# A change to a kernel

A Trainium2 kernel in raw Bass for eight cores. Each change is traced through the code before it is run; then its result is given, and at the end why.

## The reference

~~~python
import jax, jax.numpy as jnp
from jax import lax
import numpy as np
D_MODEL = 1024
BATCH = 8
SEQ = 2048
DEPTH = 2
DEC_BATCH = 128
DEC_SEQ = 4
PAST_LEN = 16384
PAGE_SIZE = 128
N_META = 16
GLA_HEADS = 4
GLA_DK = D_MODEL // 2
GLA_DV = D_MODEL
GLA_DKH = GLA_DK // GLA_HEADS
GLA_DVH = GLA_DV // GLA_HEADS
GATE_RANK = 16
GATE_TAU = 16.0
GLA_CHUNK = 64
POOL_WIDTH = D_MODEL // 2
POOL_WINDOWS = (2, 4, 8, 16)
POOL_GROUPS = len(POOL_WINDOWS)
POOL_GW = POOL_WIDTH // POOL_GROUPS
POOL_BUF = max(POOL_WINDOWS) - 1
N_BRANCH = 2
EPS = 1e-6
IN_SIZES = (GLA_DK, GLA_DK, GLA_DV, GLA_DV, POOL_WIDTH, POOL_WIDTH, GATE_RANK, N_BRANCH * D_MODEL)
IN_OFFSETS = tuple(int(o) for o in np.cumsum(IN_SIZES)[:-1])
IN_COLS = int(sum(IN_SIZES))
kernel_name = "gla_pool_hybrid_step"
def rmsnorm(x, g):
    xf = x.astype(jnp.float32)
    y = xf * lax.rsqrt(jnp.mean(xf * xf, axis=-1, keepdims=True) + EPS)
    return (y * g.astype(jnp.float32)).astype(x.dtype)
def gla_chunk_step(S, chunk):
    q, k, v, la = chunk
    qf = q.astype(jnp.float32)
    kf = k.astype(jnp.float32)
    vf = v.astype(jnp.float32)
    b = jnp.cumsum(la, axis=2)
    C = q.shape[2]
    causal = jnp.tril(jnp.ones((C, C), dtype=bool))
    diff = b[:, :, :, None, :] - b[:, :, None, :, :]
    decay = jnp.exp(jnp.where(causal[None, None, :, :, None], diff, -jnp.inf))
    A = jnp.einsum('bhid,bhjd,bhijd->bhij', qf, kf, decay)
    o = jnp.einsum('bhij,bhjv->bhiv', A, vf) + jnp.einsum('bhid,bhdv->bhiv', qf * jnp.exp(b), S)
    bC = b[:, :, -1:, :]
    kd = kf * jnp.exp(bC - b)
    S_new = jnp.exp(bC[:, :, 0, :])[..., None] * S + jnp.einsum('bhjd,bhjv->bhdv', kd, vf)
    return S_new, o
def gla_scan(q, k, v, la, S0, chunk):
    B, L, H, _ = q.shape
    DV = v.shape[-1]
    n = L // chunk
    def to_chunks(t):
        return t.reshape(B, n, chunk, H, t.shape[-1]).transpose(1, 0, 3, 2, 4)
    S, o = lax.scan(gla_chunk_step, S0.astype(jnp.float32),
                    (to_chunks(q), to_chunks(k), to_chunks(v), to_chunks(la)))
    o = o.transpose(1, 0, 3, 2, 4).reshape(B, L, H, DV)
    return o, S
def pool_mix(u_ext, n_prev, pos0, w_pool, scale):
    B, T, C = u_ext.shape
    L = T - n_prev
    uf = u_ext.astype(jnp.float32)
    cs = jnp.concatenate([jnp.zeros((B, 1, C), jnp.float32), jnp.cumsum(uf, axis=1)], axis=1)
    idx = n_prev + np.arange(L)
    pos = pos0 + np.arange(L)
    hi = cs[:, idx + 1]
    u_new = uf[:, n_prev:]
    outs = []
    for g, w in enumerate(POOL_WINDOWS):
        sl = slice(g * POOL_GW, (g + 1) * POOL_GW)
        lo = cs[:, np.maximum(idx + 1 - w, 0), sl]
        cnt = jnp.asarray(np.minimum(w, pos + 1), jnp.float32)[None, :, None]
        z = (hi[..., sl] - lo) / cnt - u_new[..., sl]
        outs.append(jnp.einsum('blc,cd->bld', z, w_pool[g].astype(jnp.float32)))
    return jnp.concatenate(outs, axis=-1) * scale.astype(jnp.float32)
def run_layer(h, prompt, S0, buf, norm_g, w_in, w_alpha, b_alpha, gla_gain, w_a,
              pool_w, pool_scale, w_b, b_merge, w_out):
    B, L, _ = h.shape
    dt = h.dtype
    xn = rmsnorm(h, norm_g)
    z = xn @ w_in
    q, k, v, ga, u, gb, alow, mg = jnp.split(z, IN_OFFSETS, axis=-1)
    q = q.reshape(B, L, GLA_HEADS, GLA_DKH) * (GLA_DKH ** -0.5)
    k = k.reshape(B, L, GLA_HEADS, GLA_DKH)
    v = v.reshape(B, L, GLA_HEADS, GLA_DVH)
    la = jax.nn.log_sigmoid(alow.astype(jnp.float32) @ w_alpha.astype(jnp.float32)
                            + b_alpha.astype(jnp.float32)) / GATE_TAU
    la = la.reshape(B, L, GLA_HEADS, GLA_DKH)
    if prompt:
        S_meta = jnp.zeros((B, GLA_HEADS, GLA_DKH, GLA_DVH), jnp.float32)
        o_m, S1 = gla_scan(q[:, :N_META], k[:, :N_META], v[:, :N_META], la[:, :N_META], S_meta, N_META)
        o_r, S_new = gla_scan(q[:, N_META:], k[:, N_META:], v[:, N_META:], la[:, N_META:], S1, GLA_CHUNK)
        o = jnp.concatenate([o_m, o_r], axis=1)
        y_pool = pool_mix(u, 0, 0, pool_w, pool_scale)
        buf_new = u[:, -POOL_BUF:]
    else:
        o, S_new = gla_scan(q, k, v, la, S0, L)
        u_ext = jnp.concatenate([buf.astype(u.dtype), u], axis=1)
        y_pool = pool_mix(u_ext, POOL_BUF, PAST_LEN, pool_w, pool_scale)
        buf_new = u_ext[:, -POOL_BUF:]
    o = o * lax.rsqrt(jnp.mean(o * o, axis=-1, keepdims=True) + EPS)
    o = o * gla_gain.astype(jnp.float32).reshape(GLA_HEADS, GLA_DVH)
    o = o.reshape(B, L, GLA_DV) * jax.nn.silu(ga.astype(jnp.float32))
    ya = o.astype(dt) @ w_a
    yb = (y_pool * jax.nn.silu(gb.astype(jnp.float32))).astype(dt) @ w_b
    gates = jax.nn.sigmoid(mg.astype(jnp.float32) + b_merge.astype(jnp.float32))
    s_a, s_b = jnp.split(gates, N_BRANCH, axis=-1)
    merged = (s_a * ya.astype(jnp.float32) + s_b * yb.astype(jnp.float32)).astype(dt)
    return h + merged @ w_out, S_new, buf_new
def setup_inputs(seed: int = 0) -> dict:
    key = jax.random.key(seed)
    ks = jax.random.split(key, 18)
    f32 = jnp.float32
    nrm = lambda k, s, sc: jax.random.normal(k, s, f32) * sc
    return {
        "x_prompt": nrm(ks[0], (BATCH, SEQ, D_MODEL), 1.0),
        "x_sample": nrm(ks[1], (DEC_BATCH, DEC_SEQ, D_MODEL), 1.0),
        "state_gla": nrm(ks[2], (DEPTH, DEC_BATCH, GLA_HEADS, GLA_DKH, GLA_DVH), 1.0),
        "state_pool": nrm(ks[3], (DEPTH, DEC_BATCH, POOL_BUF, POOL_WIDTH), 1.0),
        "meta_tokens": nrm(ks[4], (N_META, D_MODEL), 1.0),
        "norm_g": 1.0 + nrm(ks[5], (DEPTH, D_MODEL), 0.02),
        "w_in": nrm(ks[6], (DEPTH, D_MODEL, IN_COLS), D_MODEL ** -0.5),
        "w_alpha": nrm(ks[7], (DEPTH, GATE_RANK, GLA_DK), GATE_RANK ** -0.5),
        "b_alpha": 2.0 + nrm(ks[8], (DEPTH, GLA_DK), 0.5),
        "gla_gain": 1.0 + nrm(ks[9], (DEPTH, GLA_DV), 0.02),
        "w_a": nrm(ks[10], (DEPTH, GLA_DV, D_MODEL), GLA_DV ** -0.5),
        "pool_w": nrm(ks[11], (DEPTH, POOL_GROUPS, POOL_GW, POOL_GW), POOL_GW ** -0.5),
        "pool_scale": 1.0 + nrm(ks[12], (DEPTH, POOL_WIDTH), 0.02),
        "w_b": nrm(ks[13], (DEPTH, POOL_WIDTH, D_MODEL), POOL_WIDTH ** -0.5),
        "b_merge": nrm(ks[14], (DEPTH, N_BRANCH * D_MODEL), 0.02),
        "w_out": nrm(ks[15], (DEPTH, D_MODEL, D_MODEL), D_MODEL ** -0.5),
        "final_norm_g": 1.0 + nrm(ks[16], (D_MODEL,), 0.02),
    }
def reference(x_prompt, x_sample, state_gla, state_pool, meta_tokens, norm_g, w_in, w_alpha,
              b_alpha, gla_gain, w_a, pool_w, pool_scale, w_b, b_merge, w_out, final_norm_g):
    B = x_prompt.shape[0]
    meta = jnp.broadcast_to(meta_tokens[None].astype(x_prompt.dtype), (B, N_META, D_MODEL))
    hp = jnp.concatenate([meta, x_prompt], axis=1)
    hs = x_sample
    sg_p, sp_p, sg_s, sp_s = [], [], [], []
    for l in range(DEPTH):
        lw = (norm_g[l], w_in[l], w_alpha[l], b_alpha[l], gla_gain[l], w_a[l],
              pool_w[l], pool_scale[l], w_b[l], b_merge[l], w_out[l])
        hp, S_p, buf_p = run_layer(hp, True, None, None, *lw)
        hs, S_s, buf_s = run_layer(hs, False, state_gla[l], state_pool[l], *lw)
        sg_p.append(S_p)
        sp_p.append(buf_p)
        sg_s.append(S_s)
        sp_s.append(buf_s)
    y_prompt = rmsnorm(hp[:, N_META:], final_norm_g)
    y_sample = rmsnorm(hs, final_norm_g)
    return (y_prompt, y_sample, jnp.stack(sg_p), jnp.stack(sp_p), jnp.stack(sg_s), jnp.stack(sp_s))
~~~

## The kernel

This version passes the check below. Parts that the changes do not touch are left out, as marked.

~~~python
import contextlib
import numpy as np
import concourse.bass as bass
import concourse.mybir as mybir
from concourse.bass_utils import run_bass_kernel_spmd
F32 = mybir.dt.float32
BF16 = mybir.dt.bfloat16
AF = mybir.ActivationFunctionType
ALU = mybir.AluOpType
D = 1024
NL = 2
SEQ = 2048
# ... lines 13 to 15 left out
NS = NSS * TS
NMETA = 16
NM = NS + NMETA
NT = SEQ // 128 + 1
T = NM + SEQ
EPS = 1e-6
WIN = (2, 4, 8, 16)
C_Q, C_K, C_V, C_GA, C_U, C_GB, C_AL, C_MG = 0, 512, 1024, 2048, 3072, 3584, 4096, 4112
CHT = ((0, 1, 2, 3), (4, 5, 6), (7, 8, 9), (10, 11, 12), (13, 14, 15, 16))
NCH = len(CHT)
def t_off(t):
    return 0 if t == 0 else NM + (t - 1) * 128
def t_len(t):
    return NM if t == 0 else 128
# ... lines 30 to 40 stand in the diff
CF_CAUS = 128
CF_MASKM = 256
CF_INVCNT = CF_MASKM + NM
CF_ROWMASK = CF_INVCNT + 64
CF_SPLIT = CF_ROWMASK + 17
# ... lines 46 to 52 stand in the diff
    ENGS = ("pe", "act", "dve", "pool", "sp")
    debug_tags = False
    def __init__(self):
        self.ops = []
# ... lines 57 to 74 left out
    def add(self, eng, fn, r=(), w=(), dma=False, after=(), cost=300.0, lat=150.0, attach=False, tset=None):
# ... lines 76 to 116 left out
        self.ops.append(dict(eng=eng, fn=fn, deps=deps, dma=dma, token=None, cost=float(cost), lat=float(lat),
                             tag=tag, dk=dk if self.debug_tags else None, ctx=getattr(self, "ctx", None),
                             attach=attach, tset=tset))
        return i
    def list_schedule(self):
# ... lines 122 to 126 left out
        for i, op in enumerate(ops):
            for d, kind in op["deps"].items():
# ... lines 129 to 131 left out
                succ[d].append((i, soft))
                npred[i] += 1
        ready_t = [0.0] * n
        done_t = [0.0] * n
        start_t = [0.0] * n
        engs = list(self.ENGS)
# ... lines 138 to 144 stand in the diff
                heapq.heappush(pend[ops[i]["eng"]], (0.0, i))
        nsched = 0
        order = []
        last_on = {}
        while nsched < n:
            best = None
            for e in engs:
                T = free_t[e]
                while pend[e] and pend[e][0][0] <= T:
                    heapq.heappush(avail[e], heapq.heappop(pend[e])[1])
                if avail[e]:
                    st_, idx = T, avail[e][0]
                elif pend[e]:
                    st_, idx = pend[e][0]
# ... lines 159 to 162 left out
            st_, idx, e = best
# ... lines 164 to 169 left out
            if self.debug_tags:
                cd = None
                for d_ in op["deps"]:
                    if cd is None or done_t[d_] > done_t[cd]:
                        cd = d_
                op["st"] = st_
                op["crit"] = cd if (cd is not None and done_t[cd] >= st_ - 1e-6) else ("eng", last_on.get(e))
                last_on[e] = idx
# ... lines 178 to 186 stand in the diff
                    cur_set[0] = op["tset"]
                    cst += 1280.0
                free_t[e] = st_ + cst
                done_t[idx] = st_ + cst + op["lat"]
            order.append(idx)
            nsched += 1
            for j, soft in succ[idx]:
# ... lines 194 to 254 left out
    def emit(self, nc):
        self.finalize()
        ops = self.ops
        with contextlib.ExitStack() as st:
            sems = {}
            for e in self.ENGS:
                sems[("eng", e)] = st.enter_context(nc.semaphore("s_" + e))
            for k in range(N_SP_SEMS):
                sems[("dma", "sp", k)] = st.enter_context(nc.semaphore("dsp_%d" % k))
            for k in range(N_POOL_SEMS):
                sems[("dma", "pool", k)] = st.enter_context(nc.semaphore("dpl_%d" % k))
            block = st.enter_context(nc.Block())
            def run_engine(ename, eng):
                seen = {}
                for op in ops:
# ... lines 270 to 285 left out
                    if op["token"] is not None:
                        sk, val = op["token"]
                        inst.then_inc(sems[sk], 16 if op["dma"] else 1)
# ... lines 289 to 294 left out
            def _(e):
                run_engine("pe", e)
            @block.scalar
            def _(e):
                run_engine("act", e)
            @block.vector
            def _(e):
                run_engine("dve", e)
            @block.gpsimd
            def _(e):
                run_engine("pool", e)
            @block.sync
            def _(e):
                run_engine("sp", e)
def make_consts():
# ... lines 310 to 321 left out
    inv = np.zeros((4, NMETA), np.float32)
    for g, w in enumerate(WIN):
        for p in range(NMETA):
            inv[g, p] = 1.0 / min(w, p + 1)
# ... lines 326 to 332 stand in the diff
    nc = bass.Bass("TRN2", target_bir_lowering=False)
    def din(name, shape, dt=F32):
        return nc.dram_tensor(name, list(shape), dt, kind="ExternalInput").ap()
    def dout(name, shape, dt=F32):
        return nc.dram_tensor(name, list(shape), dt, kind="ExternalOutput").ap()
    xp = din("xp", [SEQ, D])
# ... lines 339 to 356 left out
    with contextlib.ExitStack() as st:
        def sb(name, shape, dt):
            return st.enter_context(nc.sbuf_tensor("sb_" + name, list(shape), dt))
        XN = sb("XN", [128, 8 * T], BF16)
        OT = sb("OT", [128, 8 * T], BF16)
        YP = sb("YP", [128, 4 * T], BF16)
        MB = sb("MB", [128, 4 * T], F32)
        RG = sb("RG", [128, RING * 512], BF16)
        class Region:
# ... lines 366 to 368 left out
            def take(self, n, dt=F32, at=None):
                nb = n * (4 if dt == F32 else 2)
                o = self.pos if at is None else at
                end = (o + nb + 255) // 256 * 256
                assert end <= self.size, (self.name, end)
                self.pos = end
                ap = self.t[:, o // 4:(o + nb) // 4]
                if dt != F32:
                    ap = ap.bitcast(dt)
                return ap, ["%s%d" % (self.name, g) for g in range(o // 256, end // 256)]
        X = Region("X", 25600)
        Y = Region("Y", 20480)
        ident_f = sb("ident_f", [128, 128], F32)
        ident_bf = sb("ident_bf", [128, 128], BF16)
        mask = sb("mask", [128, 128], BF16)
        maskm = sb("maskm", [128, NM], BF16)
        rm0 = sb("rm0", [128, C_LEN[0]], BF16)
# ... lines 386 to 396 stand in the diff
        rst = sb("rst", [128, 24], F32)
        ebc = sb("ebc", [128, 8], F32)
        ebcm = sb("ebcm", [128, 34], F32)
        gst = sb("gst", [128, 24], F32)
# ... lines 401 to 411 stand in the diff
        on, on_k = X.take(1024, BF16)
# ... lines 413 to 428 stand in the diff
        ob_pos = [0] * NCH
        def ob(c, n, name, dt=F32):
            o = 8 * C_OFF[c] + 2 * C_LEN[c] + ob_pos[c]
            nb = 2 * n if dt == F32 else n
            ob_pos[c] += (nb + 15) // 16 * 16
            assert ob_pos[c] <= 6 * C_LEN[c]
            ap = OT[:, o:o + nb]
# ... lines 436 to 445 left out
        am, am_k = sA[:, 0:NSS * 19], sA_k
        bm, bm_k = sB[:, 0:NSS * 19], sB_k
        sptok, sptok_k = ob(3, 1024, "sptok")
        zT = [ob(4, 512, "zT%d" % i, BF16) for i in range(2)]
# ... lines 450 to 463 stand in the diff
        hbx = {t: X.take(1024, at=(t - 4) * 4096) for t in range(4, 8)}
        banks = [st.enter_context(nc.psum_tensor("bank%d" % i, [128, 512], F32)) for i in range(8)]
        for i in range(8):
            S.exclusive.add("B%d" % i)
        bpos = {"P": 0, "G": 0}
        pools = {"P": (0, 1, 2, 3), "G": (4, 5, 6, 7)}
        def bank(p):
            ids = pools[p]
            i = ids[bpos[p] % len(ids)]
            bpos[p] += 1
            S.bank_gen[i] = S.bank_gen.get(i, 0) + 1
            return banks[i], "B%d@%d" % (i, S.bank_gen[i])
        def bfv(b):
            return b[:, 0:512].bitcast(BF16)
# ... lines 478 to 482 left out
        def mm(out, lhsT, rhs, start, stop, r, w, sgc=False):
            N = fsz(rhs)
            c = max(N, 128 if N > 8 else 64) / 2.4 + 3.0
            if lhsT.dtype == F32:
                c *= 4.0
            return S.add("pe", lambda e: e.matmul(out, lhsT=lhsT, rhs=rhs, start=start, stop=stop,
                                                  skip_group_check=sgc), r=r, w=w, cost=c, lat=300.0, attach=True)
        def tr(out, in_, ident, r, w):
            c = 58.0 if in_.dtype != F32 else 200.0
            return S.add("pe", lambda e: e.transpose(out, in_, ident), r=r, w=w, cost=c, lat=300.0, attach=True)
        def act(out, in_, func, r, w, bias=None, scale=None, accum_out=None):
# ... lines 494 to 506 left out
        def ecost(eng, n_, f=1.0):
# ... lines 508 to 510 left out
        def tt(eng, out, in0, in1, op, r, w, cost=None):
            return S.add(eng, lambda e: e.tensor_tensor(out=out, in0=in0, in1=in1, op=op), r=r, w=w,
                         cost=cost or ecost(eng, fsz(out)), lat=150.0)
        def ts(eng, out, in0, s1, r, w, s2=None, op0=ALU.mult, op1=None):
            c = ecost(eng, fsz(out), 0.62)
            if op1 is None:
                return S.add(eng, lambda e: e.tensor_scalar(out=out, in0=in0, scalar1=s1, scalar2=None, op0=op0),
                             r=r, w=w, cost=c, lat=150.0)
            return S.add(eng, lambda e: e.tensor_scalar(out=out, in0=in0, scalar1=s1, scalar2=s2, op0=op0, op1=op1),
                         r=r, w=w, cost=c, lat=150.0)
        def stt(out, in0, scalar, in1, op0, op1, r, w):
            return S.add("dve", lambda e: e.scalar_tensor_tensor(out=out, in0=in0, scalar=scalar, in1=in1, op0=op0,
                                                                 op1=op1), r=r, w=w, cost=ecost("dve", fsz(out)),
                         lat=150.0)
        def cp(eng, out, in_, r, w):
            if eng == "act":
                return act(out, in_, AF.Copy, r, w)
            return S.add(eng, lambda e: e.tensor_copy(out=out, in_=in_), r=r, w=w,
                         cost=ecost(eng, fsz(out), 0.7 if eng == "dve" else 1.0), lat=150.0)
        def memset(eng, ap, val, w, r=()):
            return S.add(eng, lambda e: e.memset(ap, val), r=r, w=w, cost=ecost(eng, fsz(ap)))
        def dma(out, in_, r, w, eng="sp", after=(), **kw):
            nb = 1
            for d_ in list(out.shape):
                nb *= int(d_)
# ... lines 536 to 545 stand in the diff
        def xn_tile(t, kc):
            c = CHUNK_OF[t]
            o = 8 * C_OFF[c] + kc * C_LEN[c] + t_off(t) - C_OFF[c]
            return XN[:, o:o + t_len(t)]
        def xn_keys(c):
            return ["xn%d" % t for t in CHT[c]]
# ... lines 552 to 554 left out
        def b_keys(c, h):
            return ["mb%d_%d" % (c, 2 * h), "mb%d_%d" % (c, 2 * h + 1)]
# ... lines 557 to 568 left out
        wdma = []
        def wload(l, src, width, at, cells=0, after=()):
            n_ = max(cells, (width + 511) // 512)
            assert at + n_ <= RING
            ks = ["R%d" % i for i in range(at, at + n_)]
            ap = RG[:, at * 512:(at + n_) * 512]
            wdma.append(dma(ap[:, 0:width], wpk[l][:, src:src + width], r=[], w=ks, eng="pool", after=after,
                            max_dma_last_dim=4096))
            return ap, ks
        def proj(dst, wcell, wk, c, bk, kcs=8, w0=0, m=128):
# ... lines 579 to 586 stand in the diff
        memset("dve", rmp[:, :], 1.0, w=["rm"])
        memset("dve", rmp[:, :].rearrange("p (a b) -> p a b", b=128)[:, :, 0:1], 0.0, w=["rm"], r=["rm"])
        memset("dve", rm0[:, :], 1.0, w=["rm"])
        memset("dve", rm0[:, 0:NS].rearrange("p (a b) -> p a b", b=TS)[:, :, 0:1], 0.0, w=["rm"], r=["rm"])
        memset("dve", rm0[:, NS:NS + 1], 0.0, w=["rm"], r=["rm"])
        memset("dve", rm0[:, NM:C_LEN[0]].rearrange("p (a b) -> p a b", b=128)[:, :, 0:1], 0.0, w=["rm"], r=["rm"])
        def consts():
# ... lines 594 to 600 stand in the diff
        def build_wst(l, eng):
            ks = ["ob_sA", "ob_sB", "ob_uw0", "ob_uw1"]
            wf = uw[0][0][:, 0:512]
            rr = uw[1][0][:, 0:512]
            wb0 = sA[:, 0:256].bitcast(BF16)
            wb1 = sB[:, 0:256].bitcast(BF16)
            dma(wf, wal8[l], r=[], w=ks)
# ... lines 608 to 613 left out
            tt(eng, wst[:, :], wst[:, :], wb1, ALU.add, r=ks + ["wst"], w=["wst"])
            ts(eng, wb1, rr, splitm[:, 2:3], r=ks + ["inv"], w=ks, s2=1.0, op1=ALU.mult)
            tt(eng, wst[:, :], wst[:, :], wb1, ALU.add, r=ks + ["wst"], w=["wst"])
        cnt = {"hb": 0, "xs": 0, "unit": 0, "z": 0, "S": 0, "B": 0, "mrg": 0, "sin": 0}
        def rsqrt_small(buf, key, src, dst, n, cols_n, scale):
            ts("pool", buf[0:n, dst:dst + cols_n], buf[0:n, src:src + cols_n], scale, r=[key], w=[key], s2=EPS,
               op0=ALU.mult, op1=ALU.add)
# ... lines 621 to 627 stand in the diff
            if l < 0 and t in hbx:
                h_ap, hk = hbx[t]
            else:
                h_ap, hk = hb[cnt["hb"] % 4]
                cnt["hb"] += 1
            half = [hk[0:8], hk[8:16]]
            hm = ["hbm"] if t == 0 and l <= 0 else []
            if l <= 0:
                if t == 0:
                    S.alias(["hbm"], hk)
# ... lines 638 to 645 stand in the diff
                to = t_off(t) - C_OFF[c]
                for b in range(2):
                    b_, bk_ = bank("P")
                    for kc in range(8):
                        mm(b_[0:n, 0:512], m_blk(c, kc)[:, to:to + n],
                           wo[kc // 2][0][:, (kc % 2) * 1024 + b * 512:(kc % 2) * 1024 + (b + 1) * 512], kc == 0,
                           kc == 7, r=wo[kc // 2][1] + ["mb%d_%d" % (c, kc)], w=[bk_])
# ... lines 653 to 665 left out
            if l < NL - 1:
# ... lines 667 to 671 left out
                bt, btk = bank("G")
                btb = bfv(bt)
# ... lines 674 to 676 left out
                N = C_LEN[c]
                to = t_off(t) - C_OFF[c]
                gc = (l + 1) * 40 + CL_G
                dst = XN[:, 8 * C_OFF[c]:8 * C_OFF[c] + 8 * N].rearrange("p (k m) -> p k m", m=N)[:, :, to:to + n]
                tt("dve", dst, V(btb, 8, n), cols[:, gc:gc + 8].unsqueeze(2).to_broadcast([128, 8, n]), ALU.mult,
                   r=[btk, "cols"], w=["xn%d" % t])
            else:
                stt(h_ap[0:n, :], h_ap[0:n, :], rs, fgf[0:n, :], ALU.mult, ALU.mult, r=hk + [sk] + fgf_k, w=hk)
                if t == 0:
# ... lines 686 to 707 stand in the diff
            act(MB[:, o:o + 4 * N], MB[:, o:o + 4 * N], AF.Ln, r=allk, w=allk, bias=1.0, scale=1.0)
            rm = rm0 if c == 0 else rmp
# ... lines 710 to 716 stand in the diff
        def pool_unit(l, c, g, wb, wpw):
            N = C_LEN[c]
            i = cnt["B"] % 2
# ... lines 720 to 801 left out
        def att_unit(l, h, c, wqk, wv, wga):
            N = C_LEN[c]
            u = cnt["unit"]
            cnt["unit"] += 1
            p = u % 2
            ts_ = [t for t in CHT[c] if t > 0]
            nt = len(ts_)
# ... lines 809 to 815 stand in the diff
            hp = h % 2
            em, emk = ebcm[:, 17 * hp:17 * hp + 17], "ebcm%d" % hp
            act(e_ap[:, 0:nt].unsqueeze(2), V(bb[:, base:N], nt, 128)[:, :, 127:128], AF.Exp, r=bk, w=[ek],
                scale=-1.0 / 16.0)
            if c == 0:
                act(em[:, 0:16].unsqueeze(2), bb[:, 0:NS].rearrange("p (s t) -> p s t", t=TS)[:, :, TS - 1:TS],
                    AF.Exp, r=bk, w=[emk], scale=-1.0 / 16.0)
# ... lines 823 to 834 left out
            if c == 0:
                tt("pool", kdT[:, 0:NS].rearrange("p (s t) -> p s t", t=TS),
                   k_ap[:, 0:NS].rearrange("p (s t) -> p s t", t=TS),
                   em[:, 0:16].unsqueeze(2).to_broadcast([128, NSS, TS]), ALU.mult, r=kk + [emk], w=kdT_k)
                tt("pool", kdT[:, NS:NM], k_ap[:, NS:NM], em[:, 16:17].to_broadcast([128, NMETA]), ALU.mult,
                   r=kk + [emk], w=kdT_k)
                cp("pool", q0, q_ap[:, 0:NS], r=qk, w=q0_k)
            def vproj(dst, t, bk_):
                for kc in range(8):
# ... lines 844 to 860 stand in the diff
                mm(bA[0:NM, 0:NM], k_ap[:, 0:NM], q_ap[:, 0:NM], True, True, r=kk + qk, w=[bAk])
            for j in range(nt):
                s_ = slice(base + j * 128, base + (j + 1) * 128)
                mm(bA[:, s_], k_ap[:, s_], q_ap[:, s_], True, True, r=kk + qk, w=[bAk])
            tt("dve", V(ATm, nt, 128), V(bA[:, base:N], nt, 128), mask[:, :].unsqueeze(1).to_broadcast([128, nt, 128]),
# ... lines 866 to 868 left out
            bt, btk = bank("G")
            btb = bfv(bt)
# ... lines 871 to 887 left out
            for d in range(2):
# ... lines 889 to 895 left out
                if c == 0:
                    cp("pool", z0[:, d * NM:(d + 1) * NM], z_ap[:, 0:NM], r=zk, w=z0_k)
                yield
            for j0 in range(0, nt, 2):
                pr = list(range(j0, min(j0 + 2, nt)))
                bo, bok = bank("G")
# ... lines 902 to 908 stand in the diff
                for jj, j in enumerate(pr):
# ... lines 910 to 916 stand in the diff
                    cnt["S"] += 1
                    sn_ap, snk = Sst[cnt["S"] % 3]
                    mm(o_, ATm[:, j * 128:(j + 1) * 128], vv, True, False, r=ATm_k + vkk, w=[bok])
                    mm(o_, q_ap[:, s_], sb_ap, False, True, r=qk + sbk, w=[bok])
                    stt(sn_ap, so_ap, e_ap[:, j:j + 1], bp[:, jj * 256:(jj + 1) * 256], ALU.mult, ALU.add,
# ... lines 922 to 992 left out
        def merge_unit(l, cb, c, wc):
            N = C_LEN[c]
# ... lines 995 to 1018 left out
        def run(g):
            for _ in g:
                pass
        def weave(*streams):
            tot = [float(sum(w_ for _, w_ in s_)) or 1.0 for s_ in streams]
            done = [0.0] * len(streams)
            cur = [list(s_) for s_ in streams]
            sub = [0.0] * len(streams)
            while any(cur):
                q = min((i for i in range(len(streams)) if cur[i]), key=lambda i: (done[i] + sub[i]) / tot[i])
                g, w_ = cur[q][0]
                try:
                    next(g)
                    sub[q] = min(sub[q] + w_ / 8.0, w_ * 0.99)
                except StopIteration:
# ... lines 1034 to 1056 stand in the diff
            return [(merge_unit(l, LAST + i, c, w_), 5.0) for i, w_ in enumerate(ws)]
        wo = None
        for l in range(NL):
            def b_(*cg):
# ... lines 1061 to 1113 stand in the diff
                weave(a_(4), s_(3) + so_())
            if l + 1 < NL:
                build_wst(l + 1, "pool")
            for c in range(NCH):
                S.alias(ot_rest(c), ob_keys[c])
            dma(nsp_s[l, :, 0:11, :], spool[l, :, 4:15, :], r=["ot0_0"], w=[])
            for h in range(1, 4):
                wh = load_h(l, h)
                for c in range(NCH):
                    weave([(att_unit(l, h, c, *wh), 11.0)],
                          [(sample_batch(l, h, c - 1), 2.0)] + ([(sample_out(l, h), 1.0)] if c == 4 else [])
                          if c > 0 else [])
            for cb in range(LAST):
                wc = load_c(l, cb)
                for c in ((1, 2, 3, 4, 0) if cb == 0 else range(NCH)):
# ... lines 1129 to 1135 stand in the diff
        S.emit(nc)
    return nc
def _cols_layout(norm_g, b_alpha, gla_gain, pool_scale, b_merge):
    cols = np.zeros((128, NCOLS), np.float32)
    for l in range(NL):
# ... lines 1141 to 1145 left out
        cols[:, cb + CL_BM:cb + CL_BM + 16] = b_merge[l].reshape(16, 128).T
    return cols
def _pack_weights(w_in, w_a, pool_w, w_b, w_out):
    wp = np.zeros((NL, 128, WP_TOT), np.float32)
    def blk(w, c0, m):
        kc = w.shape[0] // 128
# ... lines 1152 to 1168 stand in the diff
            o = WP_C + c * 3584
            wp[l, :, o:o + 1024] = blk(W, C_MG + c * 128, 128)
            wp[l, :, o + 1024:o + 2048] = blk(W, C_MG + 1024 + c * 128, 128)
            wp[l, :, o + 2048:o + 3072] = blk(w_a[l], c * 128, 128)
            wp[l, :, o + 3072:o + 3584] = blk(w_b[l], c * 128, 128)
        wp[l, :, WP_O:WP_O + 8192] = blk(w_out[l], 0, 1024)
    return wp
def kernel(x_prompt, x_sample, state_gla, state_pool, meta_tokens, norm_g, w_in, w_alpha, b_alpha, gla_gain,
# ... lines 1177 to 1180 left out
    cols = _cols_layout(f(norm_g), f(b_alpha), f(gla_gain), f(pool_scale), f(b_merge))
# ... lines 1182 to 1198 left out
    R = res.results
# ... lines 1200 to 1207 left out
~~~

## The check

Each version is built for the chip and then run in the instruction-level simulator with its race detector on. The run must end, and the outputs must be finite and agree with the reference within bounds. A version can fail by a data race, a semaphore race, a deadlock, NaN or inf, wrong values, a read of memory that it has not written, or a refusal by the build. The simulator fills memory that was never written with NaN and refuses most reads of bytes that still belong to an earlier tile.

## Change 1, to the kernel above

~~~diff
--- before.py
+++ after.py
@@ -30,11 +30,11 @@
 C_OFF = tuple(t_off(ts[0]) for ts in CHT)
 C_LEN = tuple(sum(t_len(t) for t in ts) for ts in CHT)
 CHUNK_OF = {t: c for c, ts in enumerate(CHT) for t in ts}
-WP_AL = 0
-WP_B = 128
+VA = 256 + 16
+WP_B = 0
 WP_PW = WP_B + 8192
 WP_H = WP_PW + 512
-WP_C = WP_H + 4 * 6144
+WP_C = WP_H + 4 * 6144 + 128
 WP_O = WP_C + 8 * 3584
 WP_TOT = WP_O + 8192
 CF_IDENT = 0
@@ -46,7 +46,7 @@
 NCF = CF_SPLIT + 3
 CL_G, CL_BA, CL_GAIN, CL_PS, CL_BM = 0, 8, 12, 20, 24
 NCOLS = 80
-RING = 36
+RING = 35
 N_SP_SEMS = 40
 N_POOL_SEMS = 8
 class Sched:
@@ -138,7 +138,7 @@
         pend = {e: [] for e in engs}
         avail = {e: [] for e in engs}
         free_t = {e: 0.0 for e in engs}
-        dma_free = [0.0]
+        dma_free = {"sp": 0.0, "pool": 0.0}
         cur_set = [0]
         for i in range(n):
             if npred[i] == 0:
@@ -178,9 +178,9 @@
             if op["dma"]:
                 issue = 60.0 if e == "sp" else 900.0
                 free_t[e] = st_ + issue
-                xfer_start = max(st_ + issue, dma_free[0])
-                dma_free[0] = xfer_start + op["cost"]
-                done_t[idx] = xfer_start + op["cost"] + 1800.0
+                xfer_start = max(st_ + issue, dma_free[e])
+                dma_free[e] = xfer_start + op["cost"]
+                done_t[idx] = xfer_start + op["cost"] + (1800.0 if e == "sp" else 4500.0)
             else:
                 cst = op["cost"]
                 if op["tset"] is not None and op["tset"] != cur_set[0]:
@@ -326,7 +326,7 @@
     cf[:, CF_INVCNT:CF_INVCNT + 64] = inv.reshape(1, -1)
     for a in range(NM):
         cf[a, CF_ROWMASK + (a // TS if a < NS else NSS)] = 1.0
-    for blk, m in ((0, 0), (1, 1), (2, 0), (3, 1), (4, 2), (6, 0)):
+    for blk, m in ((0, 0), (1, 1), (2, 2), (4, 0), (5, 1), (6, 0)):
         cf[16 * blk:16 * blk + 16, CF_SPLIT + m] = 1.0
     return cf
 def build_nc():
@@ -386,11 +386,13 @@
         rmp = sb("rmp", [128, 512], BF16)
         invcnt = sb("invcnt", [128, 64 + 20], F32)
         cols = sb("cols", [128, NCOLS], F32)
-        negc = sb("negc", [128, NCOLS], F32)
+        negc = sb("negc", [128, 8], F32)
         halfc = sb("halfc", [128, NCOLS], F32)
         negh = sb("negh", [128, 4], F32)
         wst = sb("wst", [128, 512], BF16)
         ast = sb("ast", [128, 512], BF16)
+        ast_tok = sb("ast_tok", [128, 512], BF16)
+        alr = sb("alr", [128, 64], F32)
         ar1 = sb("ar1", [128, 512], F32)
         zq0 = sb("zq0", [128, 192], F32)
         carry = sb("carry", [128, 60], F32)
@@ -401,11 +403,10 @@
         rowm = invcnt[:, 64:81]
         splitm = invcnt[:, 81:84]
         enb, enb_k = X.take(512)
-        qT, kT, v_tok = [], [], []
+        qT, kT = [], []
         for i in range(2):
             qT.append(X.take(512, BF16))
             kT.append(X.take(512, BF16))
-            v_tok.append(X.take(1024, BF16))
         kdT, kdT_k = X.take(512, BF16)
         kd_tok, kd_tok_k = X.take(512, BF16)
         ATm, ATm_k = X.take(512, BF16)
@@ -413,16 +414,17 @@
         zb = [X.take(512) for _ in range(3)]
         Sst = [X.take(256) for _ in range(3)]
         S_bf = [X.take(256, BF16) for _ in range(2)]
+        v_tok = [X.take(1024, BF16) for _ in range(2)]
         S_in = [Y.take(1024) for _ in range(2)]
         S_bfs, S_bfs_k = Y.take(1024, BF16)
         kdm, kdm_k = Y.take(2048, BF16)
         osT, osT_k = Y.take(128)
         ar1b = ar1[:, :].bitcast(BF16)
         v0, v0_k = ar1b[:, 0:256], ["v0"]
-        on0, on0_k = ar1b[:, 256:512], ["on0"]
-        kd0, kd0_k = ar1b[:, 512:640], ["kd0"]
-        kdmeta, kdmeta_k = ar1b[:, 640:768], ["kdmeta"]
-        AT0, AT0_k = ar1b[:, 768:896], ["AT0"]
+        on0, on0_k = ar1b[:, 272:528], ["on0"]
+        kd0, kd0_k = ar1b[:, 528:656], ["kd0"]
+        kdmeta, kdmeta_k = ar1b[:, 656:784], ["kdmeta"]
+        AT0, AT0_k = ar1b[:, 784:912], ["AT0"]
         z0, z0_k = zq0[:, 0:2 * NM], ["z0"]
         q0, q0_k = zq0[:, 2 * NM:2 * NM + NS // 2].bitcast(BF16), ["q0"]
         ob_keys = {c: [] for c in range(NCH)}
@@ -450,14 +452,7 @@
         utok, utok_k = ob(4, 512, "utok")
         def ot_rest(c):
             return ["ot%d_%d" % (c, h) for h in range(1, 4)] + (["ots_%d" % h for h in range(1, 4)] if c == 0 else [])
-        mrg = []
-        for i in range(2):
-            a = X.take(512, at=2048 + i * 4096)
-            b = X.take(512, at=2048 + i * 4096 + 2048)
-            mrg.append((a, b))
-        a = X.take(512, at=0)
-        b = X.take(512, at=10240)
-        mrg.append((a, b))
+        mrg = [(X.take(512, at=o0), X.take(512, at=o1)) for o0, o1 in ((2048, 4096), (21504, 6144), (0, 13312))]
         Y.pos = 0
         hb = [Y.take(1024) for _ in range(4)]
         xsb = [Y.take(1024, BF16) for _ in range(2)]
@@ -536,10 +531,12 @@
             nb *= 4 if out.dtype == F32 else 2
             if eng == "pool" and in_.dtype != out.dtype:
                 nb *= 2
+            rate = q_rate[eng]
             return S.add(eng, lambda e: e.dma_start(out=out, in_=in_, **kw), r=r, w=w, dma=True, after=after,
-                         cost=nb / 230.0)
+                         cost=nb / rate)
         def V(ap2d, nchunk, n):
             return ap2d[:, 0:nchunk * n].rearrange("p (c m) -> p c m", m=n)
+        q_rate = {"sp": 130.0, "pool": 130.0}
         def xn_rhs(c, kc):
             o = 8 * C_OFF[c] + kc * C_LEN[c]
             return XN[:, o:o + C_LEN[c]]
@@ -579,8 +576,8 @@
             for kc in range(kcs):
                 mm(dst, wcell[:, w0 + kc * m:w0 + (kc + 1) * m], xn_rhs(c, kc), kc == 0, kc == kcs - 1,
                    r=wk + xn_keys(c), w=[bk])
-        cft = RG[:, 29 * 512:31 * 512].bitcast(F32)
-        cft_k = ["R29", "R30"]
+        cft = RG[:, 25 * 512:27 * 512].bitcast(F32)
+        cft_k = ["R25", "R26"]
         dma(cft[:, 0:NCF], cf_d[:, :], r=[], w=cft_k)
         dma(cols[:, :], cols_d[:, :], r=[], w=["cols"])
         memset("dve", negh[:, :], -0.5, w=["negh"])
@@ -594,7 +591,7 @@
             act(halfc[:, :], cols[:, :], AF.Copy, r=["cols"], w=["halfc"], scale=0.5)
             cp("dve", ident_bf[:, :], cft[:, CF_IDENT:CF_IDENT + 128], r=cft_k, w=["ident_bf"])
             cp("dve", invcnt[:, :], cft[:, CF_INVCNT:CF_INVCNT + 84], r=cft_k, w=["inv"])
-            ts("dve", negc[:, :], cols[:, :], -1.0, r=["cols"], w=["negc"])
+            ts("dve", V(negc, 2, 4), V(cols, 2, 40)[:, :, CL_BA:CL_BA + 4], -1.0, r=["cols"], w=["negc"])
             cp("pool", ident_f[:, :], cft[:, CF_IDENT:CF_IDENT + 128], r=cft_k, w=["ident_f"])
             cp("pool", mask[:, :], cft[:, CF_CAUS:CF_CAUS + 128], r=cft_k, w=["mask"])
             cp("pool", maskm[:, :], cft[:, CF_MASKM:CF_MASKM + NM], r=cft_k, w=["maskm"])
@@ -621,7 +618,6 @@
             tt("pool", buf[0:n, dst:dst + cols_n], buf[0:n, dst:dst + cols_n], negh[0:n, 0:cols_n], ALU.pow,
                r=[key, "negh"], w=[key], cost=550.0)
         xdma = {}
-        xafter = {}
         def stage_d(l, t, wo):
             n = t_len(t)
             c = CHUNK_OF[t]
@@ -638,8 +634,7 @@
                     dma(h_ap[0:NS, :], xs[:, :], r=[], w=hk)
                     dma(h_ap[NS:NM, :], meta[:, :], r=[], w=["hbm"])
                 else:
-                    xdma[t] = dma(h_ap[:, :], xp[(t - 1) * 128:t * 128, :], r=[], w=hk,
-                                  after=xafter.get(t, ()) if l < 0 else ())
+                    xdma[t] = dma(h_ap[:, :], xp[(t - 1) * 128:t * 128, :], r=[], w=hk)
             else:
                 dma(h_ap[0:n, :], H1[t_off(t):t_off(t) + n, :], r=["H1_%d" % t], w=hk)
             if l >= 0:
@@ -686,22 +681,51 @@
                     dma(y_s[:, :], h_ap[0:NS, :], r=hk, w=[])
                 else:
                     dma(y_p[(t - 1) * 128:t * 128, :], h_ap[:, :], r=hk, w=[])
-        def alpha(l, c, wal):
+        def v_of(h, c, p):
+            if h > 0:
+                return v_tok[p][0], lambda j, m=1: v_tok[p][1][2 * j:2 * (j + m)]
+            o = 8 * C_OFF[c] + (2 * NM if c == 0 else 0)
+            return OT[:, o:o + 2 * (C_LEN[c] - (NM if c == 0 else 0))], lambda j, m=1: ["ot%d_0" % c]
+        def va_unit(l, c, wv):
             N = C_LEN[c]
-            ba, bak = bank("P")
-            proj(ba[:, 0:N], wal[0], wal[1], c, bak)
-            cp("act", ast[:, 0:N], ba[:, 0:N], r=[bak], w=["ast"])
-            tt("dve", ar1[96:128, 0:N], ba[96:128, 0:N], ast[96:128, 0:N], ALU.subtract, r=[bak, "ast"], w=["ar1"])
-            tt("dve", ast[32:64, 0:N], ba[32:64, 0:N], ast[32:64, 0:N], ALU.subtract, r=[bak, "ast"], w=["ast"])
-            cp("act", ast[96:128, 0:N], ar1[96:128, 0:N], r=["ar1", "ast"], w=["ast"])
-            tt("dve", ast[96:128, 0:N], ar1[96:128, 0:N], ast[96:128, 0:N], ALU.subtract, r=["ar1", "ast"], w=["ast"])
+            v_ap, v_k = v_of(0, c, 0)
+            for j, t in enumerate(CHT[c]):
+                n = t_len(t)
+                bv, bvk = bank("P")
+                for kc in range(8):
+                    mm(bv[0:n, 0:VA], xn_tile(t, kc), wv[0][:, kc * VA:(kc + 1) * VA], kc == 0, kc == 7,
+                       r=wv[1] + ["xn%d" % t], w=[bvk])
+                jj = j - (1 if c == 0 else 0)
+                if t == 0:
+                    cp("act", v0[0:n, :], bv[0:n, 0:256], r=[bvk], w=v0_k)
+                else:
+                    cp("act", v_ap[:, jj * 256:(jj + 1) * 256], bv[0:n, 0:256], r=[bvk], w=v_k(jj))
+                a4 = ast_tok[0:n, 128 * j:128 * j + 128].rearrange("p (b m) -> p b m", m=16)
+                al_ = bv[0:n, 256:VA].unsqueeze(1)
+                r4 = alr[0:n, 16 * j:16 * j + 16].unsqueeze(1)
+                ak = ["att%d" % j]
+                cp("dve", a4[:, 0:4, :], al_.to_broadcast([n, 4, 16]), r=[bvk], w=ak)
+                tt("dve", r4, al_, a4[:, 0:1, :], ALU.subtract, r=[bvk] + ak, w=["alr%d" % j])
+                cp("dve", a4[:, 4:6, :], r4.to_broadcast([n, 2, 16]), r=["alr%d" % j], w=ak)
+                tt("dve", a4[:, 6:8, :], r4.to_broadcast([n, 2, 16]), a4[:, 4:6, :], ALU.subtract,
+                   r=["alr%d" % j] + ak, w=ak)
+                yield
+            bt, btk = bank("G")
+            btb = bfv(bt)
+            o = 0
+            for j, t in enumerate(CHT[c]):
+                n = t_len(t)
+                tr(btb[:, o:o + n], ast_tok[0:n, 128 * j:128 * j + 128], ident_bf[0:n, 0:n],
+                   r=["att%d" % j, "ident_bf"], w=[btk])
+                o += n
+            cp("act", ast[:, 0:N], btb[:, 0:N], r=[btk], w=["ast"])
             yield
             for h in range(4):
                 bl, blk = bank("G")
                 mm(bl[:, 0:N], wst[:, h * 128:(h + 1) * 128], ast[:, 0:N], True, True, r=["wst", "ast"],
                    w=[blk])
                 act(b_ap(c, h), bl[:, 0:N], AF.Exp, r=[blk, "negc"], w=b_keys(c, h),
-                    bias=negc[:, l * 40 + CL_BA + h:l * 40 + CL_BA + h + 1], scale=-1.0)
+                    bias=negc[:, 4 * l + h:4 * l + h + 1], scale=-1.0)
             yield
             o = 4 * C_OFF[c]
             allk = m_keys(c)
@@ -710,7 +734,7 @@
             for h in range(4):
                 S.add("dve", lambda e, h=h: e.tensor_tensor_scan(out=b_ap(c, h), data0=rm[:, 0:N], data1=b_ap(c, h),
                                                                  initial=0.0, op0=ALU.mult, op1=ALU.add),
-                      r=["rm"] + b_keys(c, h), w=b_keys(c, h), cost=80.0 + 2.15 * N, lat=150.0)
+                      r=["rm"] + b_keys(c, h), w=b_keys(c, h), cost=80.0 + 2.8 * N, lat=150.0)
         def pool_pre(l):
             dma(sptok[0:120, :].rearrange("p (r c) -> p r c", r=2),
                 spool[l].rearrange("(r s) p c -> (s p) r c", r=2), r=[], w=sptok_k)
@@ -809,7 +833,7 @@
             base = NM if c == 0 else 0
             q_ap, qk = qT[p]
             k_ap, kk = kT[p]
-            v_ap, vk = v_tok[p]
+            v_ap, v_k = v_of(h, c, p)
             ek, bk = "ebc%d" % p, b_keys(c, h)
             e_ap = ebc[:, 4 * p:4 * p + 4]
             bb = b_ap(c, h)
@@ -844,17 +868,17 @@
                     mm(dst, xn_tile(t, kc), wv[0][:, kc * 256:(kc + 1) * 256], kc == 0, kc == 7,
                        r=wv[1] + ["xn%d" % t], w=[bk_])
             yield
-            if c == 0:
+            if c == 0 and h > 0:
                 bv, bvk = bank("P")
                 vproj(bv[0:NM, 0:256], 0, bvk)
                 cp("act", v0[0:NM, :], bv[0:NM, 0:256], r=[bvk], w=v0_k)
-            for j in range(0, nt, 2):
+            for j in range(0, nt, 2) if h > 0 else ():
                 pr = ts_[j:j + 2]
                 bv, bvk = bank("P")
                 for jj, t in enumerate(pr):
                     vproj(bv[:, jj * 256:(jj + 1) * 256], t, bvk)
                 m = len(pr)
-                cp("act", v_ap[:, j * 256:(j + m) * 256], bv[:, 0:m * 256], r=[bvk], w=vk[4 * (j // 2):4 * (j // 2) + 4])
+                cp("act", v_ap[:, j * 256:(j + m) * 256], bv[:, 0:m * 256], r=[bvk], w=v_k(j, m))
                 yield
             bA, bAk = bank("G")
             if c == 0:
@@ -902,7 +926,7 @@
                 bp, bpk = bank("G")
                 for jj, j in enumerate(pr):
                     vv = v_ap[:, j * 256:(j + 1) * 256]
-                    vkk = vk[4 * (j // 2):4 * (j // 2) + 4]
+                    vkk = v_k(j)
                     mm(bp[:, jj * 256:(jj + 1) * 256], kd_tok[:, j * 128:(j + 1) * 128], vv, True, True,
                        r=kd_tok_k + vkk, w=[bpk])
                 o_list = []
@@ -910,7 +934,7 @@
                     t = ts_[j]
                     s_ = slice(base + j * 128, base + (j + 1) * 128)
                     vv = v_ap[:, j * 256:(j + 1) * 256]
-                    vkk = vk[4 * (j // 2):4 * (j // 2) + 4]
+                    vkk = v_k(j)
                     o_ = bo[:, jj * 256:(jj + 1) * 256]
                     so_ap, sok = Sst[cnt["S"] % 3]
                     sb_ap, sbk = S_bf[cnt["S"] % 2]
@@ -1034,23 +1058,20 @@
                     cur[q].pop(0)
                     done[q] += w_
                     sub[q] = 0.0
-        def load_al(l):
-            ap, ks = wload(l, WP_AL, 128, 33, cells=3)
-            o = ap[:, 0:128].rearrange("p (k m) -> p k m", m=16).unsqueeze(2).to_broadcast([128, 8, 8, 16])
-            dst = ap[:, 128:128 + 1024].rearrange("p (k r m) -> p k r m", r=8, m=16)
-            cp("dve", dst, o, r=ks, w=ks)
-            return ap[:, 128:1152], ks
         WB_AT = (0, 5, 9, 13)
-        WC_AT = (0, 7, 14, 21, 14, 29, 0, 7)
-        WH_AT = ((17, 21, 25), (29, 0, 4), (8, 12, 16), (20, 24, 28))
+        WC_AT = (0, 7, 28, 21, 14, 28, 0, 7)
+        WH_AT = ((17, 30, 21), (25, 29, 0), (4, 8, 12), (16, 20, 24))
         LAST = 6
         def load_b(l, g, after=()):
             return wload(l, WP_B + g * 2048, 2048, WB_AT[g], after=after)
         def load_c(l, cb):
             return wload(l, WP_C + cb * 3584, 3584, WC_AT[cb])
-        def load_h(l, h, after=()):
-            o = WP_H + h * 6144
-            return [wload(l, o + 2048 * i, 2048, WH_AT[h][i], after=after) for i in range(3)]
+        def load_h(l, h, part=None):
+            o = WP_H + h * 6144 + (128 if h else 0)
+            if part is not None:
+                w_ = 8 * VA if h == 0 and part == 1 else 2048
+                return wload(l, o + 2048 * part + (128 if h == 0 and part == 2 else 0), w_, WH_AT[h][part])
+            return [load_h(l, h, i) for i in range(3)]
         def d_tiles(l, c, wo):
             return [(stage_d(l, t, wo), 7.0 if l >= 0 else 1.0) for t in CHT[c]]
         def m_units(l, c, ws):
@@ -1061,53 +1082,57 @@
                 return [(pool_unit(l, c, g, wb[g], wpw), 3.0) for c, g in cg]
             def a_(c):
                 return [(att_unit(l, 0, c, *wh), 11.0)]
-            def al_(c):
-                return [(alpha(l, c, wal), 2.5)]
+            def va_(c):
+                return [(va_unit(l, c, wh[1]), 7.0)]
             def s_(*js):
                 return [(sample_batch(l, 0, j), 2.0) for j in js]
             def so_():
                 return [(sample_out(l, 0), 1.0)]
             if l == 0:
-                wal = load_al(0)
+                wh = [None] * 3
+                wh[1] = load_h(0, 0, 1)
                 wb = [load_b(0, 0)]
                 consts()
-                for t in CHT[0][0:3]:
+                va0 = va_unit(0, 0, wh[1])
+                for t in CHT[0]:
                     run(stage_d(-1, t, None))
+                    next(va0)
                 build_wst(0, "dve")
-                run(stage_d(-1, 3, None))
                 pool_pre(0)
-                wb.append(load_b(0, 1, after=[xdma[2]]))
-                wpw = wload(0, WP_PW, 512, 4, after=[xdma[2]])
-                xafter.update({4: [wdma[1]], 5: [wdma[1]], 6: [wdma[1]], 7: [wdma[2]], 8: [wdma[2]], 9: [wdma[2]]})
-                weave(al_(0) + b_((0, 0), (0, 1)), d_tiles(-1, 1, None))
-                wb.append(load_b(0, 2, after=[xdma[6]]))
-                weave(al_(1) + b_((1, 0), (1, 1), (0, 2), (1, 2)), d_tiles(-1, 2, None))
-                wb.append(load_b(0, 3, after=[xdma[8]]))
-                xafter.update({10: [wdma[5]], 11: [wdma[5]]})
-                weave(al_(2) + b_((2, 0), (2, 1), (2, 2), (0, 3), (1, 3), (2, 3)), d_tiles(-1, 3, None))
-                wh = load_h(0, 0, after=[xdma[12]])
-                weave(al_(3) + b_((3, 0), (3, 1), (3, 2), (3, 3)), d_tiles(-1, 4, None), a_(0))
-                weave(al_(4) + b_((4, 0), (4, 1), (4, 2), (4, 3)), a_(1))
+                wb.append(load_b(0, 1))
+                wpw = wload(0, WP_PW, 512, 4)
+                wh[0] = load_h(0, 0, 0)
+                weave([(va0, 3.0)] + b_((0, 0), (0, 1)), d_tiles(-1, 1, None))
+                wb.append(load_b(0, 2))
+                wh[2] = load_h(0, 0, 2)
+                wb.append(load_b(0, 3))
+                weave(va_(1) + b_((1, 0), (1, 1), (0, 2), (1, 2)), d_tiles(-1, 2, None))
+                weave(va_(2) + b_((2, 0), (2, 1), (2, 2), (0, 3), (1, 3), (2, 3)), d_tiles(-1, 3, None))
+                weave(va_(3) + b_((3, 0), (3, 1), (3, 2), (3, 3)), d_tiles(-1, 4, None), a_(0))
+                q_rate.update(sp=230.0, pool=280.0)
+                weave(va_(4) + b_((4, 0), (4, 1), (4, 2), (4, 3)), a_(1))
                 weave(a_(2), s_(0, 1))
                 weave(a_(3), s_(2))
                 weave(a_(4), s_(3) + so_())
             else:
                 wl = [load_c(l - 1, cb) for cb in range(LAST, 8)]
-                wo = [wload(l - 1, WP_O + i * 2048, 2048, 17 + 4 * i) for i in range(4)]
-                wal = load_al(l)
+                wo = [wload(l - 1, WP_O + i * 2048, 2048, 14 + 4 * i) for i in range(4)]
+                wh = [None] * 3
+                wh[1] = load_h(l, 0, 1)
                 weave(m_units(l - 1, 0, wl))
                 for c in range(1, NCH):
-                    weave(m_units(l - 1, c, wl), d_tiles(l - 1, c - 1, wo), al_(c - 2) if c > 1 else [])
+                    weave(m_units(l - 1, c, wl), d_tiles(l - 1, c - 1, wo), va_(c - 2) if c > 1 else [])
                 for c in range(NCH):
                     S.alias(ob_keys[c], ot_rest(c))
                 wb = [load_b(l, 0)]
                 wpw = wload(l, WP_PW, 512, 4)
-                wb += [load_b(l, g) for g in range(1, 4)]
+                wb += [load_b(l, g) for g in range(1, 3)]
                 pool_pre(l)
-                c4 = [(c, g) for c in (0, 1) for g in range(4)]
-                weave(d_tiles(l - 1, 4, wo) + al_(3) + al_(4), b_(*c4))
-                wh = load_h(l, 0)
-                weave(b_((2, 0), (2, 1), (2, 2), (2, 3)), a_(0))
+                weave(d_tiles(l - 1, 4, wo) + va_(3), b_(*[(c, g) for c in (0, 1) for g in range(3)]))
+                wb.append(load_b(l, 3))
+                wh[0] = load_h(l, 0, 0)
+                wh[2] = load_h(l, 0, 2)
+                weave(b_((2, 0), (2, 1), (2, 2), (0, 3), (1, 3), (2, 3)), va_(4) + a_(0))
                 weave(b_((3, 0), (3, 1), (3, 2), (3, 3)), a_(1), s_(0))
                 weave(b_((4, 0), (4, 1), (4, 2), (4, 3)), a_(2), s_(1))
                 weave(a_(3), s_(2))
@@ -1129,7 +1154,7 @@
                     run(merge_unit(l, cb, c, wc))
         l = NL - 1
         wl = [load_c(l, cb) for cb in range(LAST, 8)]
-        wo = [wload(l, WP_O + i * 2048, 2048, 17 + 4 * i) for i in range(4)]
+        wo = [wload(l, WP_O + i * 2048, 2048, 14 + 4 * i) for i in range(4)]
         dma(fgf, fg_d[:, :], r=[], w=fgf_k)
         for c in range(NCH + 1):
             weave(m_units(l, c, wl) if c < NCH else [], d_tiles(l, c - 1, wo) if c > 0 else [])
@@ -1152,17 +1177,20 @@
         return w[:, c0:c0 + m].reshape(kc, 128, m).transpose(1, 0, 2).reshape(128, kc * m)
     for l in range(NL):
         W = w_in[l]
-        wp[l, :, WP_AL:WP_AL + 128] = W[:, C_AL:C_AL + 16].reshape(8, 128, 16).transpose(1, 0, 2).reshape(128, 128)
         for g in range(4):
             o = WP_B + g * 2048
             wp[l, :, o:o + 1024] = blk(W, C_U + g * 128, 128)
             wp[l, :, o + 1024:o + 2048] = blk(W, C_GB + g * 128, 128)
         wp[l, :, WP_PW:WP_PW + 512] = pool_w[l].transpose(1, 0, 2).reshape(128, 512)
         for h in range(4):
-            o = WP_H + h * 6144
+            o = WP_H + h * 6144 + (128 if h else 0)
             wp[l, :, o:o + 1024] = blk(W, C_Q + h * 128, 128)
             wp[l, :, o + 1024:o + 2048] = blk(W, C_K + h * 128, 128)
-            wp[l, :, o + 2048:o + 4096] = blk(W, C_V + h * 256, 256)
+            wv = W[:, C_V + h * 256:C_V + (h + 1) * 256]
+            if h == 0:
+                wv = np.concatenate([wv, W[:, C_AL:C_AL + 16]], axis=1)
+                o += 128
+            wp[l, :, WP_H + h * 6144 + (128 if h else 0) + 2048:o + 4096] = blk(wv, 0, wv.shape[1])
             wp[l, :, o + 4096:o + 5120] = blk(W, C_GA + h * 256, 128)
             wp[l, :, o + 5120:o + 6144] = blk(W, C_GA + h * 256 + 128, 128)
         for c in range(8):
~~~

### Trace

1. The hunks, in order.
- Layout constants: WP_AL goes, VA=272 is new, WP_C is 128 later than WP_H+4*6144. RING is 35.
- Scheduler: per-queue DMA times only.
- `make_consts`: split masks move.
- Buffers: `negc` is 8 wide, `ast_tok` and `alr` are new, `v_tok` moves to the end of X, the `ar1b` slices shift, `mrg` offsets change.
- `dma` cost uses `q_rate`. `cft` moves to R25 and R26. `negc` is filled by a strided read. The `xafter` pacing goes.
- `alpha` becomes `va_unit`, with `v_of` placing head 0's v in OT.
- `att_unit` skips v projection for h == 0 and uses `v_k`.
- WC_AT, WH_AT, `load_h`, both layer schedules, the `wo` cells and `_pack_weights` change.

2. SBUF space. RING loses one cell of 1024 B, `negc` falls from 320 to 32 B, `ast_tok` adds 1024 and `alr` 256. Net: -1024-288+1024+256 = -32 B. The total shrinks.

3. Region X in bytes: enb 0-2048, qT0/kT0 to 4096, qT1/kT1 to 6144, kdT to 7168, kd_tok to 8192, ATm to 9216, on to 11264, three zb to 17408, Sst to 20480, S_bf to 21504, v_tok to 25600. The assert allows exactly 25600. The `mrg` pairs are 2048 and 4096, 21504 and 6144, 0 and 13312, each 2048 B long. None overlap, and keys come from byte granules, so reuse is tracked.

4. Packed weights. Head 0: q,k at WP_H..+2048, then `blk(wv, 0, 272)`, 8*272 = 2176 wide, into WP_H+2048 : (WP_H+128)+4096, also 2176. ga follows at +4224. Head 1 starts at WP_H+6272, which is where head 0 ends (4224+2048). `load_h` part 1 reads 2176 at o+2048, part 2 reads at o+4096+128. Head 3 ends at WP_H+128+24576 = WP_C. Everything meets.

5. Could a load overwrite live ring cells? Head 0 uses 17-20, 30-34 (five cells, 30+5 = 35), 21-24. B uses 0-3, 5-8, 9-12, 13-16 and wpw cell 4. `cft` in 25-26 needs 420 floats of 512; the first later loads there are head 1's, after `consts()`. Layer 1: wl 0-13, wo 14-29, wh[1] 30-34, disjoint. After the last merge, B0, wpw, B1 and B2 take 0-12 while wo lives. B3 (13-16), wh[0] and wh[2] are loaded only after `d_tiles(l - 1, 4, wo)`. In the c4 weave g stays below 3, matching the three entries of wb. Layer 0's first weave uses g 0 and 1 after `wb.append(load_b(0, 1))`; `a_(0)` is built when wh is full. No live cell is lost.

6. Do the masks match the new splits? Old terms: hi*w0, hi*w1, mid*w0, mid*w1, hi*w2, lo*w0. New rows: blocks 0-3 hi, 4-5 mid, 6-7 lo; masks 0:0, 1:1, 2:2, 4:0, 5:1, 6:0 give the same six. Blocks 3 and 7 meet zero masks, with finite data.

7. `va_unit`, chunk 0. First trip: t=0, n=80, out bv[0:80, 0:272], inside one bank. v goes to v0, the 16 alpha columns to `a4` blocks 0-3 by a stride-zero read. `r4` = al - hi in fp32; then mid, then lo. Each `tensor_tensor` has at most one PSUM input. alr columns 0-16, up to 48-64 on the fourth tile. Transposes land at 0, 80, 208, 336, ending at 464 = C_LEN[0]; chunk 4 ends at 512 of 1024 bf16. Input, identity and output are bf16; starts and lengths are even. The transpose reads only rows 0:n, all written. The Trainium skill's PSUM page says a PE transpose of 1- or 2-byte elements never accumulates, so several in one bank do no harm.

8. Can ACT's v copy collide with DVE's `al_` copy in one bank? The PSUM page makes two engines reading one bank × quadrant an error. Both ops name `bvk`, and `S.exclusive.add("B%d" % i)` marks every bank exclusive. The body of `add` is left out, but the marking points to serialising reads too. This rests on that mechanism.

9. `negc`: `V(cols, 2, 40)[:, :, 8:12]` gives columns 8-11 and 48-51 in a [128,2,4] shape; the bias reads 4*l+h. Correct for both layers. No other user of `negc` is printed.

10. Does v in OT survive until its reads? Chunk 1 has N=384, v(j) at j*256, all under `ot1_0`. A head 0 output written inside the pair loop could overwrite v(2) before j0=2. The output writes are in left-out lines. `on` holds 1024 bf16, four tiles of 256, so it can stage a whole chunk before transposing; printed lines show no early store. Scratch `ob` starts at 2*C_LEN, just where v ends. Chunk 0's v is at 160..928 = 2*464.

11. Layer 1's v writes: `va_(c - 2)` comes after `m_units(l - 1, c - 2)` and `d_tiles` of that chunk, so merge's OT reads, the MB reads and new xn writes precede it in program order. v0 for layer 1 is written after all of layer 0's heads. `sample_out` may write chunk 0 under `ots_0`, overlapping v; it follows the chunk 0 unit by several units, though its lines are not shown.

12. Generator order: four `next(va0)` calls perform j=0..3, each after its `stage_d`. The final part runs after `build_wst` and `consts()`. Banks are taken and finished between yields. Keys from `v_k`: two granules per 512 B tile, so a pair names four, a single two. `ar1b` slices end at 912 of 1024.

13. Lost `after` edges were between loads and x tiles with their own keys; they paced traffic. Data edges remain through R and X/Y keys.

14. Weighing: weights, masks, cells, regions and shapes all agree. The riskiest new access is v in OT sharing bytes with head 0's output; its key `"ot%d_0"` orders the accesses, and the whole-chunk `on` makes a late write likely. Second is the shared bank read, covered by `S.exclusive`. The forecast is a pass, with doubt left on the unprinted output stores.

Verdict before the run: it passes the check (chance of passing: 79 in 100).

### Result

The version passed the check. It also gave the right result on a Trainium2 chip.

## Why change 1 passed

A near version gave wrong values:

~~~text
output 0 (8, 2048, 1024): relative error 1.357e-01 (under 2e-2 is asked for); farthest at (4, 1949, 146): -0.7544562816619873 for 0.8579791188240051
output 1 (128, 4, 1024): relative error 3.896e-03 (under 2e-2 is asked for); farthest at (82, 2, 471): -0.14482572674751282 for -0.12189645320177078
output 2 (2, 8, 4, 128, 256): relative error 2.205e-01 (under 2e-2 is asked for); farthest at (1, 7, 3, 85, 28): -17.24429702758789 for -0.9019127488136292
output 3 (2, 8, 15, 512): relative error 1.729e-01 (under 2e-2 is asked for); farthest at (1, 5, 12, 175): -0.9499266147613525 for 0.13041362166404724
[cut]
~~~

From that version to this one:

~~~diff
--- before.py
+++ after.py
@@ -1127,11 +1127,11 @@
                 wb = [load_b(l, 0)]
                 wpw = wload(l, WP_PW, 512, 4)
-                wb += [load_b(l, g) for g in range(1, 4)]
+                wb += [load_b(l, g) for g in range(1, 3)]
                 pool_pre(l)
-                c4 = [(c, g) for c in (0, 1) for g in range(4)]
-                weave(d_tiles(l - 1, 4, wo) + va_(3) + va_(4), b_(*c4))
+                weave(d_tiles(l - 1, 4, wo) + va_(3), b_(*[(c, g) for c in (0, 1) for g in range(3)]))
+                wb.append(load_b(l, 3))
                 wh[0] = load_h(l, 0, 0)
                 wh[2] = load_h(l, 0, 2)
-                weave(b_((2, 0), (2, 1), (2, 2), (2, 3)), a_(0))
+                weave(b_((2, 0), (2, 1), (2, 2), (0, 3), (1, 3), (2, 3)), va_(4) + a_(0))
                 weave(b_((3, 0), (3, 1), (3, 2), (3, 3)), a_(1), s_(0))
                 weave(b_((4, 0), (4, 1), (4, 2), (4, 3)), a_(2), s_(1))
~~~

The tightest place is the weight ring in layer 1. This change moves `wo` to `14 + 4 * i`, cells 14-29. `WB_AT = (0, 5, 9, 13)` stands as before and gives the fourth B load cells 13-16. Both use 14, 15 and 16. In the kernel before the change `wo` began at 17, so the two were disjoint.

What keeps it right is program order: `wb.append(load_b(l, 3))` comes after the weave with `d_tiles(l - 1, 4, wo)`, the last reader of `wo`. That weave's B units stop at `range(3)`. The loads into 17-20 and 21-24 also come after it.

The near version issued `load_b(l, g) for g in range(1, 4)` before that weave. The dependencies by cell key then put the load before chunk 4's reads, so `wo[0]` held mostly u/gb weights. This is an ordered overwrite, hence finite wrong values.

The message fits: token 1949 lies in tile 16, in chunk 4; outputs 2 and 3 are farthest off at layer index 1; output 1, from chunk 0, stays at 3.896e-03. Moving `va_(4)` looks neutral, since it already stood after `d_tiles` in its stream; alone, not run. The rule comes from the code.

The trace in hindsight. The forecast was right. Step 5 decided it: it put B0, wpw, B1 and B2 in 0-12 while `wo` lives, and B3 in 13-16 only after `d_tiles(l - 1, 4, wo)`. It did not say outright that 14-16 are shared, and the last step ranked the v placement in OT as riskier. Steps 8, 10 and 11 rested on left-out lines: the body of `add`, head 0's output stores, and `sample_out`. The pass settles those doubts for this version in the check, and the right result on the chip agrees for that run.

To carry over. When a change moves a long-lived weight block in a hand-placed ring, intersect its new cells with every load issued before its last reader in program order. Dependency tracking by cell orders an early overwrite but does not make it right.
